# A change to a kernel

A Trainium2 kernel in Tile. Each change is traced through the code before it is run; then its result is given, and at the end why.

## The inputs

From the reference program:

~~~python
D_MODEL = 1024
BATCH = 1
SEQ = 1024
DEPTH = 1
N_MIXERS = 3
EPS = 1e-6
ATTN_GROUPS = ((128, 1), (512, 4), (2048, 16))
ATTN_N_GROUPS = len(ATTN_GROUPS)
ATTN_HEADS_PER_GROUP = 8
ATTN_HEAD_DIM = 64
ATTN_BLOCK = 128
ATTN_GROUP_WIDTH = ATTN_HEADS_PER_GROUP * ATTN_HEAD_DIM
ATTN_IN_WIDTH = ATTN_N_GROUPS * 3 * ATTN_GROUP_WIDTH
CONV_CHANNELS = D_MODEL
CONV_WIDTH = 31
HGRN_EXPAND = 128
HGRN_HEADS = D_MODEL // HGRN_EXPAND
HGRN_KEY_DIM = HGRN_HEADS * HGRN_EXPAND
HGRN_HEAD_V = D_MODEL // HGRN_HEADS
HGRN_VALUE_DIM = HGRN_HEADS * HGRN_HEAD_V
HGRN_CHUNK = 64
FFN_HIDDEN = 2816
FFN_CONV_WIDTH = 3
N_ATTN_LAYERS = len(range(0, DEPTH, N_MIXERS))
N_CONV_LAYERS = len(range(1, DEPTH, N_MIXERS))
N_HGRN_LAYERS = len(range(2, DEPTH, N_MIXERS))
kernel_name = "hybrid_dilated_attn_conformer_hgrn2_trunk"
_drawn_inputs = setup_inputs
def setup_inputs(seed: int = 0) -> dict:
    key = jax.random.key(seed)
    ks = iter(jax.random.split(key, 32))
    D = D_MODEL
    F2 = 2 * FFN_HIDDEN
    def nrm(shape, scale):
        return scale * jax.random.normal(next(ks), shape, jnp.float32)
    def gain(shape):
        return 1.0 + nrm(shape, 0.02)
    return {
        "x": nrm((BATCH, SEQ, D), 1.0),
        "mixer_norm": gain((DEPTH, D)),
        "ffn_norm": gain((DEPTH, D)),
        "attn_w_in": nrm((N_ATTN_LAYERS, D, ATTN_IN_WIDTH), D ** -0.5),
        "attn_q_gain": gain((N_ATTN_LAYERS, ATTN_N_GROUPS, ATTN_HEAD_DIM)),
        "attn_k_gain": gain((N_ATTN_LAYERS, ATTN_N_GROUPS, ATTN_HEAD_DIM)),
        "attn_w_out": nrm((N_ATTN_LAYERS, ATTN_GROUP_WIDTH, D), ATTN_GROUP_WIDTH ** -0.5),
        "conv_w_in": nrm((N_CONV_LAYERS, D, 2 * CONV_CHANNELS), D ** -0.5),
        "conv_b_in": nrm((N_CONV_LAYERS, 2 * CONV_CHANNELS), 0.02),
        "conv_dw_w": nrm((N_CONV_LAYERS, CONV_WIDTH, CONV_CHANNELS), CONV_WIDTH ** -0.5),
        "conv_dw_b": nrm((N_CONV_LAYERS, CONV_CHANNELS), 0.02),
        "conv_ln_g": gain((N_CONV_LAYERS, CONV_CHANNELS)),
        "conv_ln_b": nrm((N_CONV_LAYERS, CONV_CHANNELS), 0.02),
        "conv_w_out": nrm((N_CONV_LAYERS, CONV_CHANNELS, D), CONV_CHANNELS ** -0.5),
        "conv_b_out": nrm((N_CONV_LAYERS, D), 0.02),
        "hgrn_w_in": nrm((N_HGRN_LAYERS, D, 2 * HGRN_KEY_DIM + 2 * HGRN_VALUE_DIM), D ** -0.5),
        "hgrn_lb_logits": nrm((DEPTH, HGRN_KEY_DIM), 1.0),
        "hgrn_norm_g": gain((N_HGRN_LAYERS, HGRN_VALUE_DIM)),
        "hgrn_w_out": nrm((N_HGRN_LAYERS, HGRN_VALUE_DIM, D), HGRN_VALUE_DIM ** -0.5),
        "ffn_w_up": nrm((DEPTH, D, F2), D ** -0.5),
        "ffn_conv_w": nrm((DEPTH, FFN_CONV_WIDTH, F2), FFN_CONV_WIDTH ** -0.5),
        "ffn_conv_b": nrm((DEPTH, F2), 0.02),
        "ffn_w_down": nrm((DEPTH, FFN_HIDDEN, D), FFN_HIDDEN ** -0.5),
    }
def setup_inputs(seed=0):
    import zlib
    import numpy as np
    out = dict(_drawn_inputs(seed))
    spreads = {}
    factors = {'mixer_norm': 8.0,
     'ffn_norm': 3.78,
     'attn_q_gain': 8.0,
     'attn_k_gain': 8.0,
     'ffn_conv_b': 3.773}
    for name, (base, spread) in spreads.items():
        noise = np.random.default_rng([zlib.crc32(name.encode()), seed]).standard_normal(out[name].shape)
        drawn = base * np.exp(spread * noise) if base else spread * noise
        out[name] = __import__('jax').numpy.asarray(drawn.astype(out[name].dtype))
    for name, factor in factors.items():
        out[name] = (out[name] * factor).astype(out[name].dtype)
    return out
~~~

## The kernel

This version passes the check below. Parts that the changes do not touch are left out, as marked.

~~~python
from contextlib import ExitStack
import concourse.bass as bass
import concourse.tile as tile
from concourse import mybir
from concourse.masks import make_identity
from concourse._compat import with_exitstack
F32 = mybir.dt.float32
F32R = mybir.dt.float32r
I32 = mybir.dt.int32
AF = mybir.ActivationFunctionType
ALU = mybir.AluOpType
AX = mybir.AxisListType
PSUM = bass.MemoryType.PSUM
DRAM = bass.MemoryType.DRAM
P = 128
S = 1024
D = 1024
KT = D // P
NH = 8
DH = 64
GW = NH * DH
F = 2816
NF = F // P
EPS = 1e-6
NEG = -1e30
WA = 11
WB = 10
LA = 2
T = dict(v=2.6, vs=0.85, w=3.1, norm=-0.2, val=0.6, kept=3.2, scale=2.5, hT=4.2, hs=4.45, sc=6.45,
# ... lines 30 to 33 left out
def trunk(ctx: ExitStack, tc: tile.TileContext, x, mixer_norm, ffn_norm, w_in, q_gain, k_gain,
          w_out, w_up, conv_w, conv_b, w_down, out):
    nc = tc.nc
    const = ctx.enter_context(tc.tile_pool(name="const", bufs=1))
    ident = const.tile([P, P], F32, name="ident")
    make_identity(nc, ident)
    gbc = const.tile([P, D], F32, name="gbc")
    half = const.tile([P, 8], F32, name="half")
    nc.gpsimd.memset(half, -0.5)
    mask = const.tile([P, 2, 2, P], F32, name="mask")
    qpos = const.tile([P, 2], F32, name="qpos")
    mask2 = const.tile([P, P], F32, name="mask2")
    cw = const.tile([P, 4, 2 * NF], F32, name="cw")
# ... lines 47 to 52 left out
    gains = const.tile([P, 6], F32, name="gains")
    dram = ctx.enter_context(tc.tile_pool(name="dram", bufs=1, space=DRAM))
    ud = {(g, hf): dram.tile([S, 264], F32, name=f"ud{g}{hf}") for g in range(3) for hf in range(2)}
    od = dram.tile([S, GW], F32, name="od")
    small = ctx.enter_context(tc.tile_pool(name="small", bufs=4))
    def rstd(ss, n, count):
        t = small.tile([P, 8], F32, name="ms")
        r = small.tile([P, 8], F32, name="rs")
        nc.gpsimd.tensor_scalar(t[:, :n], ss, 1.0 / count, EPS, op0=ALU.mult, op1=ALU.add)
        nc.gpsimd.tensor_tensor(r[:, :n], t[:, :n], half[:, :n], op=ALU.pow)
        return r[:, :n]
    pw = tc.tile_pool(name="pw", bufs=1, side="left", reuse_waits="tile")
    AW = pw.__enter__()
    hh = AW.tile([P, KT + 1, S], F32R, name="hh")
    hl = AW.tile([P, KT + 1, S], F32R, name="hl")
    pa = tc.tile_pool(name="pa", bufs=1, side="right", reuse_waits="tile")
    A = pa.__enter__()
    pq = tc.tile_pool(name="pq", bufs=1, space=PSUM, side="left", reuse_waits="tile")
    PQ = pq.__enter__()
    ppa = tc.tile_pool(name="ppa", bufs=1, space=PSUM, side="right", reuse_waits="tile")
    PA = ppa.__enter__()
    class Normed:
        def __init__(self, i, xt):
            self.i, self.xt = i, xt
            self.n = A.tile([P, D], F32, name="xn", tag="sm", bufs=2)
            ss = small.tile([P, 1], F32, name="ss1")
            nc.scalar.activation(self.n, xt, AF.Square, accum_out=ss)
            self.r = rstd(ss, 1, D)
        def scale(self):
            nc.vector.scalar_tensor_tensor(self.n, self.xt, self.r, gbc, op0=ALU.mult, op1=ALU.mult)
        def turn(self, q):
            pt = PA.tile([P, 4, P], F32, name="xT", tag="s", bufs=2)
            for j in range(4):
                kt = 4 * q + j
                nc.tensor.transpose(pt[:, j], self.n[:, kt * P:(kt + 1) * P], ident)
            dst = (slice(None), slice(4 * q, 4 * q + 4), slice(self.i * P, (self.i + 1) * P))
            nc.scalar.copy(hh[dst], pt)
            nc.vector.tensor_sub(hl[dst], pt, hh[dst].bitcast(F32))
    slot0 = {2: 0, 1: 8, 0: 7}
    def toks(g, t, k, c):
        return t[:, (k + slot0[g]) % (KT + 1), c * P:(c + 1) * P]
    def reorder(g, k):
        for t, copy in ((hh, nc.scalar.copy if k % 2 else nc.vector.tensor_copy), (hl, nc.gpsimd.tensor_copy)):
# ... lines 96 to 101 left out
            else:
                src = src.rearrange("p (r b e c n) -> p b c e r n", r=4, b=2, e=2, c=4)
                dst = dst.rearrange("p (b c e r n) -> p b c e r n", r=4, b=2, e=2, c=4)
                for b in range(2):
                    for e in range(2):
                        copy(dst[:, b, :, e], src[:, b, :, e])
    def rows(g, t, c):
        t = t.rearrange("(n r) c -> r n c", r=8)
        if g == 0:
            return t[:, c * 16:(c + 1) * 16]
        if g == 1:
            r, b = divmod(c, 2)
            return t[r::4, b * 64:(b + 1) * 64]
        return t[c]
    units = [(2, 0), (2, 1), (1, 0), (1, 1), (0, 0), (0, 1)]
    last = {4: 0, 5: 1}
    Ws = {}
    def load_x(i):
        xt = A.tile([P, D], F32, name="xt", tag="wraw", bufs=4)
        nc.sync.dma_start(xt, rows(2, x, i))
        return xt
    raws = {}
    def load_raw(u, kt):
        g, hf = units[u]
        if u == 0 and kt in (3, 4):
            raw = A.tile([P, D], F32, name="raw0", tag="wraw", bufs=4)[:, :768]
            raw = raw.rearrange("p (t c) -> p t c", t=3)
        else:
            raw = AW.tile([P, 3, 256], F32, name="raw", bufs=3)
        src = w_in[kt * P:(kt + 1) * P, g * 3 * GW:(g + 1) * 3 * GW]
        nc.sync.dma_start(raw, src.rearrange("p (t c) -> p t c", t=3)[:, :, hf * 256:(hf + 1) * 256])
        raws[u, kt] = raw
    def load_w(u, kt):
        w = AW.tile([P, 2, 768], F32R, name="w", bufs=WA)
        rv = raws[u, kt].rearrange("p t c -> p (t c)")
        nc.scalar.copy(w[:, 0], rv)
        (nc.vector if kt in (0, 2, 4, 5, 7) else nc.gpsimd).tensor_sub(w[:, 1], rv, w[:, 0].bitcast(F32))
        Ws[u, kt] = w
    class Block:
        def __init__(self, u, n):
            self.u = u
            self.g, self.hf = units[u]
            self.c = n
            self.has_prev = n > 0 if self.g == 0 else self.g == 1 and n % 2 == 1
            self.prev = None
            self.pT, self.pt = {}, {}
        def project(self, k):
            if k == 0:
                self.qk = PQ.tile([P, 512], F32, name="qk", bufs=2)
            a, b = toks(self.g, hh, k, self.c), toks(self.g, hl, k, self.c)
            w = Ws[self.u, k]
            nc.tensor.matmul(self.qk, a, w[:, 0, :512], start=k == 0, stop=False)
            nc.tensor.matmul(self.qk, a, w[:, 1, :512], start=False, stop=False)
            nc.tensor.matmul(self.qk, b, w[:, 0, :512], start=False, stop=k == KT - 1)
        def project_v(self, k):
            if k == 0:
                self.vp = PA.tile([P, 256], F32, name="vp", bufs=1)
            a, b = toks(self.g, hh, k, self.c), toks(self.g, hl, k, self.c)
            w = Ws[self.u, k]
            nc.tensor.matmul(self.vp, a, w[:, 0, 512:], start=k == 0, stop=False)
            nc.tensor.matmul(self.vp, a, w[:, 1, 512:], start=False, stop=False)
            nc.tensor.matmul(self.vp, b, w[:, 0, 512:], start=False, stop=k == KT - 1)
        def norm(self):
            self.qn = A.tile([P, 8, DH], F32, name="qn", bufs=2)
            nc.scalar.activation(self.qn.rearrange("p h d -> p (h d)"), self.qk, AF.Square)
            ss = small.tile([P, 8], F32, name="ss8")
            nc.vector.tensor_reduce(ss, self.qn, axis=AX.X, op=ALU.add)
            self.r = rstd(ss, 8, DH)
        def scale(self):
            nc.vector.tensor_tensor(self.qn, self.qk.rearrange("p (h d) -> p h d", d=DH),
                                    self.r[:, :, None].to_broadcast([P, 8, DH]), op=ALU.mult)
        def values(self):
            self.v = v = A.tile([P, 4, 2, DH], F32R, name="v", bufs=4)
            vv = self.vp.rearrange("p (h d) -> p h d", h=4)
            nc.scalar.copy(v[:, :, 0], vv)
            nc.vector.tensor_sub(v[:, :, 1], vv, v[:, :, 0].bitcast(F32))
        def own(self, z, e):
            hd = slice(e * DH, (e + 1) * DH)
            if self.has_prev:
                return self.kT[hd, z, :, P:]
            return self.kT[hd, z].rearrange("p a (e k) -> p a e k", e=2)[:, :, e]
        def kept(self):
            self.kT = kT = A.tile([P, 2, 2, 2 * P], F32R, name="kT", bufs=2)
# ... lines 185 to 195 left out
        def heads_T(self):
            self.tr = PA.tile([P, 4, P], F32, name="tr", tag="tr", bufs=2)
            for j in range(4):
                nc.tensor.transpose(self.tr[:, j], self.qn[:, 2 * j:2 * j + 2], ident)
        def heads_split(self):
            g, tr = self.g, self.tr
            self.qT = qT = A.tile([P, 2, 2, P], F32R, name="qT", bufs=2)
# ... lines 203 to 216 left out
        def scores(self):
            self.lo = lo = 0 if self.has_prev else P
            self.nk = 2 if self.has_prev else 1
            sc = [PA.tile([P, 2, 2 * P], F32, name=f"s{e}", tag="s", bufs=2) for e in range(2)]
# ... lines 221 to 235 left out
        def softmax(self):
            g, hf, c, lo, src = self.g, self.hf, self.c, self.lo, self.src
            if self.u not in last:
                st = A.tile([P, 264], F32, name="ust", bufs=2)
            else:
                self.mt = A.tile([P, 3, 264], F32, name="mt", bufs=2)
# ... lines 242 to 245 left out
            self.sm = sm = A.tile([P, 4, 2 * P], F32, name="sm", tag="sm", bufs=2)
# ... lines 247 to 253 left out
        def weights_T(self, p):
            lo, nk = self.lo, self.nk
            self.pt[p] = pt = PA.tile([P, 2, nk, P], F32, name="pt", tag="tr", bufs=2)
            for e in range(2):
                for j in range(nk):
                    nc.tensor.transpose(pt[:, e, j], self.sm[:, 2 * p + e, lo + j * P:lo + (j + 1) * P],
                                        ident)
        def weights_split(self, p):
            nk, pt = self.nk, self.pt[p]
            self.pT[p] = pT = A.tile([P, 2, 2, nk, P], F32R, name="pT", tag="pt", bufs=2)
            nc.scalar.copy(pT[:, 0], pt)
            nc.vector.tensor_sub(pT[:, 1], pt, pT[:, 0].bitcast(F32))
        def attend(self, p):
            nk, pT = self.nk, self.pT[p]
            vs = (self.prev.v, self.v) if self.has_prev else (self.v,)
            if p == 0:
                self.uo = PA.tile([P, 4, 2, DH], F32, name="u", bufs=1)
# ... lines 271 to 278 left out
        def finish(self):
            g, hf, c, st, uo = self.g, self.hf, self.c, self.st, self.uo
            nc.vector.tensor_reduce(st[:, 0:256].rearrange("p (h d) -> p h d", h=4),
                                    uo.rearrange("p h z d -> p h d z"), axis=AX.X, op=ALU.add)
            if self.u in last:
                self.merge()
            else:
                nc.sync.dma_start(rows(g, ud[g, hf], c), st)
        def merge_weights(self):
            if self.u not in last:
                return
            mt = self.mt
            nm = small.tile([P, 4], F32, name="nm")
            neg, sums = mt[:, :, 256:260], mt[:, :, 260:264]
            nc.vector.tensor_reduce(nm, neg.rearrange("p g h -> p h g"), axis=AX.X, op=ALU.min)
            e = small.tile([P, 3, 4], F32, name="e")
            nc.vector.tensor_tensor(e, nm[:, None, :].to_broadcast([P, 3, 4]), neg, op=ALU.subtract)
            nc.scalar.activation(e, e, AF.Exp)
            z3 = small.tile([P, 3, 4], F32, name="z3")
            nc.gpsimd.tensor_tensor(z3, e, sums, op=ALU.mult)
            z = small.tile([P, 4], F32, name="z")
            nc.gpsimd.tensor_add(z, z3[:, 0], z3[:, 1])
            nc.gpsimd.tensor_add(z, z, z3[:, 2])
            self.e, self.z = e, z
        def merge_others(self):
            if self.u not in last:
                return
            mt = self.mt
            rz = small.tile([P, 4], F32, name="rz")
            nc.vector.reciprocal(rz, self.z)
            self.f = f = small.tile([P, 3, 4], F32, name="f")
            nc.gpsimd.tensor_tensor(f, self.e, rz[:, None, :].to_broadcast([P, 3, 4]), op=ALU.mult)
            self.o3 = o3 = [mt[:, gg, 0:256].rearrange("p (h d) -> p h d", h=4) for gg in range(2)]
            for gg in range(2):
                nc.gpsimd.tensor_tensor(o3[gg], o3[gg], f[:, gg, :, None].to_broadcast([P, 4, DH]),
                                        op=ALU.mult)
            nc.gpsimd.tensor_add(o3[0], o3[0], o3[1])
        def merge(self):
            hf = self.hf
            o = A.tile([P, 4, DH], F32, name="o", bufs=2)
            nc.vector.tensor_tensor(o, self.st[:, 0:256].rearrange("p (h d) -> p h d", h=4),
                                    self.f[:, 2, :, None].to_broadcast([P, 4, DH]), op=ALU.mult)
            nc.gpsimd.tensor_add(o, o, self.o3[0])
            nc.sync.dma_start(rows(self.g, od, self.c)[..., hf * 256:(hf + 1) * 256],
                              o.rearrange("p h d -> p (h d)"))
    plan = []
    def at(t, f, *args):
        plan.append((t, len(plan), f, args))
    xs = {}
    def get_x(i):
        xs[i] = load_x(i)
    def get_gain():
        nc.sync.dma_start(gbc, mixer_norm.to_broadcast([P, D]))
    def first(i):
        xs[i] = Normed(i, xs[i])
    def tp_gains():
        grow = A.tile([P, 4, P], F32, name="grow", tag="qn", bufs=2)[:6, 0]
        for t in range(2):
            nc.sync.dma_start(grow[0:3, t * DH:(t + 1) * DH], q_gain)
            nc.sync.dma_start(grow[3:6, t * DH:(t + 1) * DH], k_gain)
        tp = PA.tile([P, 512], F32, name="tp", tag="tr", bufs=2)
        nc.tensor.transpose(tp[:, :6], grow, ident[:6, :6])
        nc.vector.tensor_scalar(gains[:, 0:3], tp[:, 0:3], DH ** -0.5, None, op0=ALU.mult)
        nc.vector.tensor_copy(gains[:, 3:6], tp[:, 3:6])
    def make_masks():
        places = A.tile([P, 8, P], F32, name="kpos", tag="wraw", bufs=4)
        kpos, kint = places[:, 0:2], places[:, 2:4].bitcast(I32)
        nc.gpsimd.iota(kint[:, 0], pattern=[[1, 8], [8, 16]], base=0, channel_multiplier=0)
        nc.gpsimd.iota(kint[:, 1], pattern=[[1, 2], [2, 64]], base=0, channel_multiplier=0)
        nc.gpsimd.tensor_copy(kpos, kint)
        kp = PA.tile([P, 4, P], F32, name="kp", tag="tr", bufs=2)
        for g in range(2):
            nc.tensor.transpose(kp[:, g], kpos[:, g], ident)
        nc.vector.tensor_copy(qpos, kp[:, 0:2, 0])
        for g in range(2):
            for j, beyond in enumerate((ALU.is_lt, ALU.is_gt)):
                nc.vector.tensor_scalar(mask[:, g, j], kpos[:, g], qpos[:, g:g + 1], NEG, op0=beyond,
                                        op1=ALU.mult)
    blocks = [Block(u, n) for u in range(6) for n in range(8)]
    early = [(-20, -19.6, -19.35, -18), (-19.1, -17.8, -17.65, .5)]
    for i in range(8):
        t = early[i] if i < 2 else (8 * i - 12, 8 * i + T["xf"], 8 * i + T["xs"], 8 * i + T["xt"])
        at(t[0], get_x, i)
        at(t[1], first, i)
        at(t[2], lambda i: xs[i].scale(), i)
        at(t[3], lambda i: xs[i].turn(0), i)
# ... lines 365 to 371 left out
    SP = WA - KT
    for u in range(6):
        wt = {}
        for kt in range(KT):
            if u == 0:
                t = lead = (-19.5, -19.3, -19.2)[kt] if kt < 3 else -18 + .1 * kt
            elif kt < SP:
                t = 64 * u - 32 + T["wp"] + 4 * kt
                lead = t - 3
# ... lines 381 to 385 left out
            at(t, load_w, u, kt)
    for i, b in enumerate(blocks):
        b.prev = blocks[i - 1] if b.has_prev else None
        for k in range(KT):
            at(8 * i + k, b.project, k)
            at(8 * i + T["vs"] * k + T["v"], b.project_v, k)
        e = 8 * i + 8
        for name, (step, *args) in dict(
                norm=(b.norm,), val=(b.values,), kept=(b.kept,), scale=(b.scale,), hT=(b.heads_T,),
                hs=(b.heads_split,), sc=(b.scores,), sm=(b.softmax,), w0=(b.weights_T, 0),
                ws0=(b.weights_split, 0), w1=(b.weights_T, 1), ws1=(b.weights_split, 1),
                mw=(b.merge_weights,), a0=(b.attend, 0), a1=(b.attend, 1), mo=(b.merge_others,),
                fin=(b.finish,)).items():
            late = not b.has_prev and (T["bd"] if name in ("sc", "sm") else T["bh"] if name in ("hT", "hs") else 0)
            at(e + T[name] + late, step, *args)
    N = 8 * len(blocks)
    xd = dram.tile([S, D], F32, name="xd")
    gd = dram.tile([F, S], F32, name="gd")
    class M:
        wo, ol, oT, x1, n2, h, pt = {}, {}, {}, {}, {}, {}, {}
    def wide(name):
        return M.B.tile([P, D], F32, name=name, tag="wide", bufs=11)
    def ring(name, shape):
        return M.B.tile(shape, F32R, name=name, tag="ring", bufs=12)
    def load_wo(kt):
        M.wo[kt] = A.tile([P, D], F32, name="wraw", tag="wraw", bufs=4)
        nc.sync.dma_start(M.wo[kt], w_out[kt * P:(kt + 1) * P, :])
    def second_phase():
        nonlocal pw
        pw.__exit__(None, None, None)
        pw = tc.tile_pool(name="pb", bufs=1, side="left", reuse_waits="tile")
        M.B = pw.__enter__()
        nc.sync.dma_start(gbc, ffn_norm.to_broadcast([P, D]))
    def split(raw, name, eng):
        h, l = (ring(name + z, list(raw.shape)) for z in "hl")
        nc.scalar.copy(h, raw)
        eng.tensor_sub(l, raw, h.bitcast(F32))
        return h, l
    def split_wo(kt):
        M.wo[kt] = split(M.wo[kt], "wo", nc.gpsimd if kt == 1 else nc.vector)
    def load_x1(i):
        M.x1[i] = wide("x1")
        nc.sync.dma_start(M.x1[i], x[i * P:(i + 1) * P, :])
    def load_o(i):
        if i < 2:
            ol = A.tile([P, GW], F32, name="ol", tag="qn", bufs=2)
        else:
            ol = wide("ol")[:, :GW]
        nc.sync.dma_start(ol, od[i * P:(i + 1) * P, :])
        M.ol[i] = ol
    def turn_o(i):
        tr = PA.tile([P, 4, P], F32, name="otr", tag="vp", bufs=1)
        for j in range(4):
            nc.tensor.transpose(tr[:, j], M.ol[i][:, j * P:(j + 1) * P], ident)
        M.oT[i] = oT = ring("oT", [P, 2, 4, P])
        nc.scalar.copy(oT[:, 0], tr)
        nc.vector.tensor_sub(oT[:, 1], tr, oT[:, 0].bitcast(F32))
    def out_project(i, hf):
        y = PQ.tile([P, 512], F32, name="y", tag="qk", bufs=2)
        oT = M.oT[i]
        cs = slice(hf * 512, (hf + 1) * 512)
        for kt in range(4):
            wh, wl = M.wo[kt]
            nc.tensor.matmul(y, oT[:, 0, kt], wh[:, cs], start=kt == 0, stop=False)
            nc.tensor.matmul(y, oT[:, 0, kt], wl[:, cs], start=False, stop=False)
            nc.tensor.matmul(y, oT[:, 1, kt], wh[:, cs], start=False, stop=kt == 3)
        x1 = M.x1[i]
        nc.vector.tensor_add(x1[:, cs], x1[:, cs], y)
    def norm2(i):
        M.n2[i] = n = wide("xn")
        ss = small.tile([P, 1], F32, name="ss1")
        nc.scalar.activation(n, M.x1[i], AF.Square, accum_out=ss)
        r = rstd(ss, 1, D)
        nc.vector.scalar_tensor_tensor(n, M.x1[i], r, gbc, op0=ALU.mult, op1=ALU.mult)
        nc.sync.dma_start(xd[i * P:(i + 1) * P, :], M.x1[i])
    def turn2(i, q):
        if q == 0:
            M.h[i] = wide("h").rearrange("p (k t) -> p k t", t=P)
        M.pt[i, q] = pt = PA.tile([P, 4, P], F32, name="xT", tag="s", bufs=2)
        for j in range(4):
            kt = 4 * q + j
            nc.tensor.transpose(pt[:, j], M.n2[i][:, kt * P:(kt + 1) * P], ident)
        if q == 0 or i % 2 == 0:
            nc.scalar.copy(M.h[i][:, 4 * q:4 * q + 4], pt)
    def make_b1():
        M.b1 = [M.B.tile([P, 2, 4, 512], F32R, name=f"b1{z}", bufs=1) for z in range(2)]
    def make_bt():
        ppe = tc.tile_pool(name="pe", bufs=1, side="right", reuse_waits="tile")
        M.pe = ppe
        M.E = ppe.__enter__()
        M.bt = [M.E.tile([P, 5, 4, 512], F32R, name=f"bt{z}", bufs=1) for z in range(2)]
    def put(dst, src, eng):
        nc.scalar.copy(dst[0], src)
        eng.tensor_sub(dst[1], src, dst[0].bitcast(F32))
    def even(i):
        c = slice(i // 2 * P, (i // 2 + 1) * P)
        put([b[:, :, :, c] for b in M.b1], M.h[i].rearrange("p (a k) t -> p a k t", a=2), nc.gpsimd)
    def odd(i, step, eng=None):
        c = slice(i // 2 * P, (i // 2 + 1) * P)
        e, o = M.h[i - 1], M.h[i]
        e0, e1, o0, o1 = e[:, :4], e[:, 4:], o[:, :4], o[:, 4:]
        if step == 0:
            x0, x1 = M.pt[i, 0], M.pt[i, 1]
            nc.vector.tensor_sub(e0, x0, e0)
            nc.vector.tensor_sub(o0, x1, o0)
            nc.vector.tensor_sub(o1, x1, e0)
            put([b[:, 4, :, c] for b in M.bt], x1, nc.vector)
            nc.vector.tensor_sub(e1, e1, o1)
        elif step == 1:
            put([b[:, 0:2, :, c] for b in M.bt], e.rearrange("p (a k) t -> p a k t", a=2), eng)
        else:
            put([b[:, 2:4, :, c] for b in M.bt], o.rearrange("p (a k) t -> p a k t", a=2), eng)
    def conv_consts(step):
        if step == 0:
            M.crow = wide("crow").rearrange("p (k j) -> p k j", j=P)[:, :4]
            nc.sync.dma_start(M.crow[:2 * NF, 0:3], conv_w.rearrange("k (j p) -> j k p", p=P))
            nc.sync.dma_start(M.crow[:2 * NF, 3], conv_b.rearrange("o (j p) -> (o j) p", p=P))
            return
        cp = PA.tile([P, 4, 2 * NF], F32, name="cp", tag="tr", bufs=2)
        for k in range(4):
            nc.tensor.transpose(cp[:, k], M.crow[:2 * NF, k], ident[:2 * NF, :2 * NF])
        nc.vector.tensor_copy(cw, cp)
    class Pair:
        def __init__(self, n):
            self.n = n
            self.acc = {}
        def load(self):
            self.raw = []
            for j in (self.n, self.n + NF):
                r = wide("uraw").rearrange("p (k f) -> p k f", f=P)
                nc.sync.dma_start(r, w_up[:, j * P:(j + 1) * P].rearrange("(k p) f -> p k f", p=P))
                self.raw.append(r)
        def first(self):
            self.X = split(self.raw[0], "wx", nc.gpsimd)
        def sums(self, step):
            g, r = self.raw
            if step == 0:
                self.sy = s = wide("sy").rearrange("p (k f) -> p k f", f=P)
                nc.vector.tensor_add(s[:, :4], r[:, :4], r[:, 4:])
                nc.vector.tensor_sub(s[:, 4:], s[:, :4], g[:, :4])
            else:
                self.sz = s = wide("sz").rearrange("p (k f) -> p k f", f=P)
                nc.vector.tensor_sub(s[:, :4], g[:, 4:], self.sy[:, 4:])
                nc.vector.tensor_sub(s[:, 4:], g[:, :4], r[:, :4])
        def second(self):
            self.Y = split(self.sy, "wy", nc.gpsimd)
        def third(self):
            self.Z = split(self.sz, "wz", nc.gpsimd)
        def fourth(self):
            v = ring("wv", [P, 2, 4, P])
            put([v[:, 0], v[:, 1]], self.raw[1][:, 4:], nc.gpsimd)
            self.V = v[:, 0], v[:, 1]
        def product(self, p):
            W, s, (b, j), bank, begin = {
                1: ("X", 0, ("b1", 0), "a", True), 2: ("X", 4, ("b1", 1), "b", True),
                5: ("Y", 0, ("bt", 0), "c", True), 6: ("Y", 4, ("bt", 3), "a", False),
                3: ("Z", 0, ("bt", 4), "c", False), 7: ("Z", 4, ("bt", 2), "a", False),
                4: ("V", 0, ("bt", 1), "a", False)}[p]
            if begin:
                pool, tag, bufs = (M.PL, "b", 2) if bank == "b" or self.n == 0 and bank == "a" else (M.PR, bank, 3)
                self.acc[bank] = pool.tile([P, 512], F32, name="u" + bank, tag=tag, bufs=bufs)
            acc, w, a = self.acc[bank], getattr(self, W), getattr(M, b)
            for k in range(4):
                for n, (z, y) in enumerate(((0, 0), (0, 1), (1, 0))):
                    nc.tensor.matmul(acc, w[z][:, s + k], a[y][:, j, k], start=begin and k == 0 and n == 0,
                                     stop=k == 3 and n == 2, skip_group_check=True)
            self.evict(p)
        def part(self, name):
            return M.E.tile([P, 512], F32, name=name, tag="part", bufs=4)
        def evict(self, p):
            acc = self.acc
            if p == 1:
                self.p1 = self.part("p1")
                nc.scalar.copy(self.p1, acc["a"])
            elif p == 2:
                u = wide("ug")
                self.ug, self.g4 = u, u.rearrange("p (j e t) -> p e j t", e=2, t=P)
                nc.vector.tensor_add(self.g4[:, 0], self.four(self.p1), self.four(acc["b"]))
            elif p == 5:
                self.p5 = self.part("p5")
                nc.scalar.copy(self.p5, acc["c"])
            elif p == 6:
                self.u2 = self.part("u2")
                nc.scalar.copy(self.u2, acc["a"])
            elif p == 3:
                nc.vector.tensor_add(self.g4[:, 1], self.four(self.u2), self.four(acc["c"]))
            elif p == 7:
                u = wide("uu")
                self.uu, self.u4 = u, u.rearrange("p (j e t) -> p e j t", e=2, t=P)
                nc.vector.tensor_add(self.u4[:, 1], self.four(self.p5), self.four(acc["a"]))
            else:
                nc.scalar.copy(self.u4[:, 0], self.four(acc["a"]))
        @staticmethod
        def four(t):
            return t.rearrange("p (j t) -> p j t", t=P)
        def conv(self, up):
            u, j = (self.uu, self.n + NF) if up else (self.ug, self.n)
            c = wide("c")
            nc.scalar.activation(c, u, AF.Identity, scale=cw[:, 2, j:j + 1], bias=cw[:, 3, j:j + 1])
            for k in (1, 2):
                nc.vector.scalar_tensor_tensor(c[:, k:], u[:, :S - k], cw[:, 2 - k, j:j + 1], c[:, k:],
                                               op0=ALU.mult, op1=ALU.add)
            if up:
                self.cu = c
            else:
                self.cg = c
        def silu(self):
            nc.scalar.activation(self.cg, self.cg, AF.Silu)
        def gate(self):
            nc.vector.tensor_mul(self.cu, self.cg, self.cu)
            nc.sync.dma_start(gd[self.n * P:(self.n + 1) * P, :], self.cu)
    pairs = [Pair(n) for n in range(NF)]
    at(N + 1.05, second_phase)
    at(N + 1.06, make_b1)
    for kt in range(4):
        at(N - 12, load_wo, kt)
        at(N + T[f"so{kt}"], split_wo, kt)
    order = [0, 1, 2, 3, 4, 6, 5, 7]
    for p, i in enumerate(order):
        t = N + T["t0"] + 6 * p
        at(t - 8 if i < 2 else t - 7, load_o, i)
# ... lines 607 to 615 left out
        if i % 2 == 0:
            at(t + 12.2, even, i)
        elif i < 5:
            at(t + 9.35, odd, i, 0)
            at(t + 14.6, odd, i, 1, nc.gpsimd)
            at(t + 14.7, odd, i, 2, nc.vector)
    t = N + T["t0"] + 42
    at(N + 15, lambda: pa.__exit__(None, None, None))
    at(N + 15.1, make_bt)
    at(t - 20, conv_consts, 0)
    at(t - 12, conv_consts, 1)
    at(t - 10, pairs[0].load)
    at(t - 3, pairs[0].first)
    at(t + 3, pairs[1].load)
    def left_banks():
        pq.__exit__(None, None, None)
        M.pl = tc.tile_pool(name="pl", bufs=1, space=PSUM, side="left", reuse_waits="tile")
        M.PL = M.pl.__enter__()
    at(t + 6.4, left_banks)
    ET = mybir.EngineType
    ctx.enter_context(tc.manual_schedule(engines={ET.PE, ET.Activation, ET.DVE, ET.Pool}))
    for _, _, f, args in sorted(plan, key=lambda x: x[:2]):
        f(*args)
    raws = {}
    def load_down(m):
        h, f = divmod(m, NF)
        w, g = wide("draw"), wide("graw")[:, :512]
        nc.sync.dma_start(w, w_down[f * P:(f + 1) * P, :])
        nc.sync.dma_start(g, gd[f * P:(f + 1) * P, h * 512:(h + 1) * 512])
        raws[m] = w, g
    ready = {}
    def split_down(m):
        w, g = raws.pop(m)
        gs = ring("g", [P, 2, 512])
        put([gs[:, 0], gs[:, 1]], g, nc.vector)
        ready[m] = gs, split(w, "wd", nc.gpsimd)
    def down(acc, m, i, first, last):
        gs, (wh, wl) = ready[m]
        ts = slice(i * P, (i + 1) * P)
        for o in range(2):
            y, cs = acc[i, o], slice(o * 512, (o + 1) * 512)
            nc.tensor.matmul(y, gs[:, 0, ts], wh[:, cs], start=first, stop=False)
            nc.tensor.matmul(y, gs[:, 0, ts], wl[:, cs], start=False, stop=False)
            nc.tensor.matmul(y, gs[:, 1, ts], wh[:, cs], start=False, stop=last)
    p0, p1, p2 = pairs[:3]
    odd(5, 0)
    p1.first()
    p0.product(1)
    p0.product(2)
    p2.load()
# ... lines 666 to 668 left out
    odd(7, 0)
    ppa.__exit__(None, None, None)
    M.pr = tc.tile_pool(name="pr", bufs=1, space=PSUM, side="right", reuse_waits="tile")
    M.PR = M.pr.__enter__()
    odd(5, 2, nc.gpsimd)
    p1.product(1)
    p2.first()
    p1.product(2)
    p0.sums(0)
    p0.second()
    odd(7, 1, nc.vector)
    p2.product(1)
    odd(7, 2, nc.gpsimd)
    p0.sums(1)
    p2.product(2)
    p0.third()
    p0.product(5)
    p0.fourth()
    p1.sums(0)
    p0.product(6)
    p1.second()
    p1.sums(1)
    p0.product(3)
    p0.conv(False)
    p1.third()
    p0.product(7)
    p0.silu()
    p1.product(5)
    p0.product(4)
    p1.fourth()
    p0.conv(True)
    pairs[3].load()
    p1.product(6)
    p2.sums(0)
    p0.gate()
    p2.second()
    p1.product(3)
    p2.sums(1)
    p1.product(7)
    p1.conv(False)
    p2.third()
    p1.silu()
    p2.product(5)
    p1.product(4)
    p1.conv(True)
    p2.fourth()
    p2.product(6)
    pairs[3].first()
    p1.gate()
    p2.product(3)
    pairs[3].sums(0)
    p2.product(7)
    p2.conv(False)
    pairs[3].sums(1)
    for n in range(3, NF + 1):
        old, p, new = pairs[n - 1], *((pairs + [None] * 3)[n:n + 2])
        if p:
            p.product(1)
            p.second()
        if new:
            new.load()
        old.silu()
        old.product(4)
        old.conv(True)
        if p is None:
            split_down(1)
            old.gate()
            break
        p.product(2)
        p.third()
        if not new:
            load_down(0)
        p.product(5)
        old.gate()
        p.fourth()
        if not new:
            load_down(1)
        p.product(6)
        if new:
            new.first()
        else:
            split_down(0)
            load_down(2)
        p.product(3)
        if new:
            new.sums(0)
        p.product(7)
        p.conv(False)
        if new:
            new.sums(1)
    AHEAD, TAIL = 3, 3
    for h in range(2):
        acc = {}
        for n, (i, o) in enumerate([(i, o) for i in range(4) for o in range(2)]):
            pool, tag, bufs = (M.PL, "b", 2) if n < 2 else (M.PR, "ac"[n % 2], 3)
            acc[i, o] = pool.tile([P, 512], F32, name="y", tag=tag, bufs=bufs)
        for f in range(NF):
            m = h * NF + f
            if m + AHEAD < 2 * NF:
                load_down(m + AHEAD)
            if m + AHEAD - 1 < 2 * NF:
                split_down(m + AHEAD - 1)
            if f == NF - 4:
                xt = []
                for i in range(4):
                    xt.append(wide("x2"))
                    r = (4 * h + i) * P
                    nc.sync.dma_start(xt[i], xd[r:r + P, :])
            if f < NF - TAIL:
                for i in range(4):
                    down(acc, m, i, f == 0, False)
        for i in range(4):
            for f in range(NF - TAIL, NF):
                down(acc, h * NF + f, i, False, f == NF - 1)
            r = (4 * h + i) * P
            for o in range(2):
                cs = slice(o * 512, (o + 1) * 512)
                nc.vector.tensor_add(xt[i][:, cs], xt[i][:, cs], acc[i, o])
                if h == 1 and i == 3:
                    nc.sync.dma_start(out[r:r + P, cs], xt[i][:, cs])
            if h == 0 or i < 3:
                nc.sync.dma_start(out[r:r + P, :], xt[i])
    for p in (M.pr, M.pl, M.pe, pw):
        p.__exit__(None, None, None)
_INS = ["x", "mixer_norm", "ffn_norm", "attn_w_in", "attn_q_gain", "attn_k_gain", "attn_w_out",
        "ffn_w_up", "ffn_conv_w", "ffn_conv_b", "ffn_w_down"]
_SQUEEZE = {"x", "attn_w_in", "attn_q_gain", "attn_k_gain", "attn_w_out", "ffn_w_up", "ffn_conv_w",
            "ffn_w_down"}
def kernel(**inputs):
    import numpy as np
    import concourse.bacc as bacc
    from concourse.bass_utils import run_bass_kernel_spmd
    nc = bacc.Bacc("TRN2", target_bir_lowering=False, num_devices=1, dynamic_dma_scratch_size=1024)
    arrays, args = {}, []
    for name in _INS:
# ... lines 804 to 808 left out
        args.append(nc.dram_tensor(f"in_{name}", a.shape, mybir.dt.from_np(a.dtype),
                                   kind="ExternalInput").ap())
    o = nc.dram_tensor("out", (S, D), F32, kind="ExternalOutput").ap()
    with tile.TileContext(nc) as tc:
        trunk(tc, *args, o)
    r = run_bass_kernel_spmd(nc, [arrays], core_ids=[0])
    return r.results[0]["out"].reshape(1, S, D)
~~~

## The check

Each version is built for the chip and then run in the instruction-level simulator with its race detector on. The run must end, and the outputs must be finite and agree with the reference within bounds. A version can fail by a data race, a semaphore race, a deadlock, NaN or inf, wrong values, a read of memory that it has not written, or a refusal by the build. The simulator fills memory that was never written with NaN and refuses most reads of bytes that still belong to an earlier tile. Tile gives a tile its slot at its first write; tiles of one tag take their slots in the order in which the code first writes them, while other ready work may be reordered; a deadlock over slots is found when the kernel is built. The race detector takes semaphore waits and drains, with what follows from them, as order. Queue order serves between TensorE's matmuls and transposes, except in the row-tile case below; on another engine it does not order a compute instruction's write after an earlier compute instruction's read, whatever the distance. It also counts as data races, when nothing orders them, two engines on one PSUM bank and 32-partition quadrant, reads included; two matmuls from different row tiles of one tiling mode into one bank and quadrant; and two Pool instructions in which different Q7 cores both read or both write the same 16 partitions, the cores being counted from each operand's start partition. A wait on an engine's compute instruction covers its earlier compute instructions. Most reads of SBUF or PSUM bytes last written under another tensor's name are refused, padding included.

## Change 1, to the kernel above

~~~diff
--- before.py
+++ after.py
@@ -400,11 +400,14 @@
             at(e + T[name] + late, step, *args)
     N = 8 * len(blocks)
     xd = dram.tile([S, D], F32, name="xd")
-    gd = dram.tile([F, S], F32, name="gd")
+    gd = {name: dram.tile([F // 2, w], F32, name="gd" + name)
+          for name, w in dict(e=512, o=S, s=S, s3=512, s4=512).items()}
     class M:
         wo, ol, oT, x1, n2, h, pt = {}, {}, {}, {}, {}, {}, {}
     def wide(name):
-        return M.B.tile([P, D], F32, name=name, tag="wide", bufs=11)
+        return M.B.tile([P, D], F32, name=name, tag="wide", bufs=9)
+    def held(name):
+        return M.B.tile([P, D], F32, name=name, tag="held", bufs=2)
     def ring(name, shape):
         return M.B.tile(shape, F32R, name=name, tag="ring", bufs=12)
     def load_wo(kt):
@@ -430,7 +433,7 @@
         if i < 2:
             ol = A.tile([P, GW], F32, name="ol", tag="qn", bufs=2)
         else:
-            ol = wide("ol")[:, :GW]
+            ol = held("ol")[:, :GW]
         nc.sync.dma_start(ol, od[i * P:(i + 1) * P, :])
         M.ol[i] = ol
     def turn_o(i):
@@ -452,7 +455,7 @@
         x1 = M.x1[i]
         nc.vector.tensor_add(x1[:, cs], x1[:, cs], y)
     def norm2(i):
-        M.n2[i] = n = wide("xn")
+        M.n2[i] = n = held("xn")
         ss = small.tile([P, 1], F32, name="ss1")
         nc.scalar.activation(n, M.x1[i], AF.Square, accum_out=ss)
         r = rstd(ss, 1, D)
@@ -460,7 +463,7 @@
         nc.sync.dma_start(xd[i * P:(i + 1) * P, :], M.x1[i])
     def turn2(i, q):
         if q == 0:
-            M.h[i] = wide("h").rearrange("p (k t) -> p k t", t=P)
+            M.h[i] = (held if i == 7 else wide)("h").rearrange("p (k t) -> p k t", t=P)
         M.pt[i, q] = pt = PA.tile([P, 4, P], F32, name="xT", tag="s", bufs=2)
         for j in range(4):
             kt = 4 * q + j
@@ -468,7 +471,9 @@
         if q == 0 or i % 2 == 0:
             nc.scalar.copy(M.h[i][:, 4 * q:4 * q + 4], pt)
     def make_b1():
-        M.b1 = [M.B.tile([P, 2, 4, 512], F32R, name=f"b1{z}", bufs=1) for z in range(2)]
+        M.pb1 = tc.tile_pool(name="b1", bufs=1, side="left", reuse_waits="tile")
+        b1 = M.pb1.__enter__()
+        M.b1 = [b1.tile([P, 2, 4, 512], F32R, name=f"b1{z}", bufs=1) for z in range(2)]
     def make_bt():
         ppe = tc.tile_pool(name="pe", bufs=1, side="right", reuse_waits="tile")
         M.pe = ppe
@@ -509,6 +514,7 @@
         def __init__(self, n):
             self.n = n
             self.acc = {}
+            self.rows = slice(n // 2 * P, (n // 2 + 1) * P)
         def load(self):
             self.raw = []
             for j in (self.n, self.n + NF):
@@ -580,7 +586,7 @@
             return t.rearrange("p (j t) -> p j t", t=P)
         def conv(self, up):
             u, j = (self.uu, self.n + NF) if up else (self.ug, self.n)
-            c = wide("c")
+            c = held("c") if up else wide("c")
             nc.scalar.activation(c, u, AF.Identity, scale=cw[:, 2, j:j + 1], bias=cw[:, 3, j:j + 1])
             for k in (1, 2):
                 nc.vector.scalar_tensor_tensor(c[:, k:], u[:, :S - k], cw[:, 2 - k, j:j + 1], c[:, k:],
@@ -593,7 +599,25 @@
             nc.scalar.activation(self.cg, self.cg, AF.Silu)
         def gate(self):
             nc.vector.tensor_mul(self.cu, self.cg, self.cu)
-            nc.sync.dma_start(gd[self.n * P:(self.n + 1) * P, :], self.cu)
+            if self.n % 2 == 0:
+                nc.sync.dma_start(gd["e"][self.rows], self.cu[:, :512])
+            else:
+                nc.sync.dma_start(gd["o"][self.rows], self.cu)
+        def outer(self, step):
+            if self.n % 2 == 0:
+                return
+            e, o = pairs[self.n - 1].cu, self.cu
+            a, b = gbc[:, :512], gbc[:, 512:]
+            s3 = mask.rearrange("p a b c -> p (a b c)")
+            if step == 0:
+                nc.vector.tensor_add(a, e[:, 512:], o[:, 512:])
+                nc.vector.tensor_sub(s3, e[:, :512], e[:, 512:])
+                nc.sync.dma_start(gd["s3"][self.rows], s3)
+            else:
+                nc.vector.tensor_sub(b, a, e[:, :512])
+                nc.vector.tensor_sub(o[:, :512], o[:, :512], b)
+                nc.sync.dma_start(gd["s"][self.rows], gbc)
+                nc.sync.dma_start(gd["s4"][self.rows], o[:, :512])
     pairs = [Pair(n) for n in range(NF)]
     at(N + 1.05, second_phase)
     at(N + 1.06, make_b1)
@@ -636,27 +660,71 @@
     ctx.enter_context(tc.manual_schedule(engines={ET.PE, ET.Activation, ET.DVE, ET.Pool}))
     for _, _, f, args in sorted(plan, key=lambda x: x[:2]):
         f(*args)
-    raws = {}
+    NK = NF // 2
+    steps = [(p, k) for p in (1, 2, 6, 5, 7, 3, 4) for k in range(NK)]
+    G, W, ready = {}, {}, {}
+    gsrc = {1: ("e", 0), 2: ("o", 0), 6: ("s", 512), 5: ("s", 0), 7: ("s3", 0), 3: ("s4", 0), 4: ("o", 512)}
+    def quarter(name, k, pool):
+        W[name, k] = w = pool.tile([P, 512], F32, name="w" + name, bufs=NK)
+        r, c = (2 * k + int(name[1]) - 1) * P, (int(name[2]) - 1) * 512
+        nc.sync.dma_start(w, w_down[r:r + P, c:c + 512])
     def load_down(m):
-        h, f = divmod(m, NF)
-        w, g = wide("draw"), wide("graw")[:, :512]
-        nc.sync.dma_start(w, w_down[f * P:(f + 1) * P, :])
-        nc.sync.dma_start(g, gd[f * P:(f + 1) * P, h * 512:(h + 1) * 512])
-        raws[m] = w, g
-    ready = {}
-    def split_down(m):
-        w, g = raws.pop(m)
+        p, k = steps[m]
+        if p == 1:
+            quarter("B11", k, M.RL)
+        name, c = gsrc[p]
+        G[m] = g = wide("graw")[:, :512]
+        nc.sync.dma_start(g, gd[name][k * P:(k + 1) * P, c:c + 512])
+        if p == 2:
+            quarter("B21", k, M.RR)
+            quarter("B12", k, M.RR)
+        elif p == 6:
+            quarter("B22", k, M.RR)
+    def split_down(m, eng=None):
+        eng = eng or nc.vector
+        p, k = steps[m]
+        if p == 6:
+            W["T2", k] = M.RR.tile([P, 512], F32, name="wT2", bufs=NK)
+            nc.vector.tensor_sub(W["T2", k], W["B22", k], W["B11", k])
+        elif p == 7:
+            nc.vector.tensor_sub(W["B12", k], W["B22", k], W["B12", k])
+        elif p == 4:
+            nc.vector.tensor_sub(W["T2", k], W["B21", k], W["T2", k])
+        ws = ring("wd", [P, 2, 512])
+        put([ws[:, 0], ws[:, 1]], W[{1: "B11", 2: "B21", 6: "T2", 5: "B11", 7: "B12", 3: "B22", 4: "T2"}[p], k], eng)
         gs = ring("g", [P, 2, 512])
-        put([gs[:, 0], gs[:, 1]], g, nc.vector)
-        ready[m] = gs, split(w, "wd", nc.gpsimd)
-    def down(acc, m, i, first, last):
-        gs, (wh, wl) = ready[m]
+        put([gs[:, 0], gs[:, 1]], G.pop(m), nc.vector)
+        ready[m] = gs, ws
+        if p == 2:
+            nc.vector.tensor_sub(W["B11", k], W["B12", k], W["B11", k])
+    def down(m, i):
+        (p, k), (gs, ws) = steps[m], ready[m]
+        y = acc[p in (2, 5, 3), i]
         ts = slice(i * P, (i + 1) * P)
-        for o in range(2):
-            y, cs = acc[i, o], slice(o * 512, (o + 1) * 512)
-            nc.tensor.matmul(y, gs[:, 0, ts], wh[:, cs], start=first, stop=False)
-            nc.tensor.matmul(y, gs[:, 0, ts], wl[:, cs], start=False, stop=False)
-            nc.tensor.matmul(y, gs[:, 1, ts], wh[:, cs], start=False, stop=last)
+        f = k == 0 and p in (1, 2, 5)
+        for n, (z, w) in enumerate(((0, 0), (0, 1), (1, 0))):
+            nc.tensor.matmul(y, gs[:, z, ts], ws[:, w], start=f and n == 0, stop=k == NK - 1 and n == 2,
+                             skip_group_check=True)
+    X = {}
+    ends = {1: (0, (0, 0), False), 2: (1, 1, True), 6: (0, (0, 1), False), 5: (1, (1, 1), False),
+            7: (0, 5, True), 3: (1, 6, True), 4: (0, (1, 0), True)}
+    def quadrant(a, i):
+        r, c = ends[a][1]
+        return slice((4 * r + i) * P, (4 * r + i + 1) * P), slice(c * 512, (c + 1) * 512)
+    def load_x2(p, i):
+        if p == 6:
+            X[p, i] = x = M.RL.tile([P, 512], F32, name="x6", bufs=4)
+        else:
+            if i % 2 == 0:
+                X[p] = held("x2")
+            X[p, i] = x = X[p][:, i % 2 * 512:(i % 2 + 1) * 512]
+        nc.sync.dma_start(x, xd[quadrant(p, i)])
+    def sum_up(p, i):
+        b, a, done = ends[p]
+        a = a if isinstance(a, int) else p
+        nc.vector.tensor_add(X[a, i], X[a, i], acc[b, i])
+        if done:
+            nc.sync.dma_start(out[quadrant(a, i)], X[a, i])
     p0, p1, p2 = pairs[:3]
     odd(5, 0)
     p1.first()
@@ -715,6 +783,7 @@
     p2.product(6)
     pairs[3].first()
     p1.gate()
+    p1.outer(0)
     p2.product(3)
     pairs[3].sums(0)
     p2.product(7)
@@ -727,19 +796,24 @@
             p.second()
         if new:
             new.load()
+        pairs[n - 2].outer(1)
         old.silu()
         old.product(4)
         old.conv(True)
         if p is None:
-            split_down(1)
+            split_down(1, nc.gpsimd)
             old.gate()
             break
         p.product(2)
         p.third()
         if not new:
+            M.pb1.__exit__(None, None, None)
+            M.rl = tc.tile_pool(name="rl", bufs=1, side="left", reuse_waits="tile")
+            M.RL = M.rl.__enter__()
             load_down(0)
         p.product(5)
         old.gate()
+        old.outer(0)
         p.fourth()
         if not new:
             load_down(1)
@@ -747,7 +821,7 @@
         if new:
             new.first()
         else:
-            split_down(0)
+            split_down(0, nc.gpsimd)
             load_down(2)
         p.product(3)
         if new:
@@ -756,39 +830,36 @@
         p.conv(False)
         if new:
             new.sums(1)
-    AHEAD, TAIL = 3, 3
-    for h in range(2):
-        acc = {}
-        for n, (i, o) in enumerate([(i, o) for i in range(4) for o in range(2)]):
-            pool, tag, bufs = (M.PL, "b", 2) if n < 2 else (M.PR, "ac"[n % 2], 3)
-            acc[i, o] = pool.tile([P, 512], F32, name="y", tag=tag, bufs=bufs)
-        for f in range(NF):
-            m = h * NF + f
-            if m + AHEAD < 2 * NF:
-                load_down(m + AHEAD)
-            if m + AHEAD - 1 < 2 * NF:
-                split_down(m + AHEAD - 1)
-            if f == NF - 4:
-                xt = []
-                for i in range(4):
-                    xt.append(wide("x2"))
-                    r = (4 * h + i) * P
-                    nc.sync.dma_start(xt[i], xd[r:r + P, :])
-            if f < NF - TAIL:
-                for i in range(4):
-                    down(acc, m, i, f == 0, False)
-        for i in range(4):
-            for f in range(NF - TAIL, NF):
-                down(acc, h * NF + f, i, False, f == NF - 1)
-            r = (4 * h + i) * P
-            for o in range(2):
-                cs = slice(o * 512, (o + 1) * 512)
-                nc.vector.tensor_add(xt[i][:, cs], xt[i][:, cs], acc[i, o])
-                if h == 1 and i == 3:
-                    nc.sync.dma_start(out[r:r + P, cs], xt[i][:, cs])
-            if h == 0 or i < 3:
-                nc.sync.dma_start(out[r:r + P, :], xt[i])
-    for p in (M.pr, M.pl, M.pe, pw):
+    M.pe.__exit__(None, None, None)
+    M.rr = tc.tile_pool(name="rr", bufs=1, side="right", reuse_waits="tile")
+    M.RR = M.rr.__enter__()
+    AHEAD, LEAD, TAIL = 5, 2, 3
+    acc = {}
+    for n, (b, i) in enumerate([(b, i) for b in range(2) for i in range(4)]):
+        pool, tag, bufs = (M.PL, "b", 2) if n < 2 else (M.PR, "ac"[n % 2], 3)
+        acc[b, i] = pool.tile([P, 512], F32, name="y", tag=tag, bufs=bufs)
+    load_down(3)
+    load_down(4)
+    for m, (p, k) in enumerate(steps):
+        if m + AHEAD < len(steps):
+            load_down(m + AHEAD)
+        if m + LEAD < len(steps):
+            split_down(m + LEAD)
+        if m in (1, 2):
+            pairs[-1].outer(m - 1)
+        if k == NK - 4 and p in (1, 6, 5, 4):
+            for i in range(4):
+                load_x2(p, i)
+        if m > NK and 1 <= k <= 4:
+            sum_up(steps[m - NK][0], k - 1)
+        if m < len(steps) - TAIL:
+            for i in range(4):
+                down(m, i)
+    for i in range(4):
+        for n in range(len(steps) - TAIL, len(steps)):
+            down(n, i)
+        sum_up(4, i)
+    for p in (M.pr, M.pl, M.rr, M.rl, pw):
         p.__exit__(None, None, None)
 _INS = ["x", "mixer_norm", "ffn_norm", "attn_w_in", "attn_q_gain", "attn_k_gain", "attn_w_out",
         "ffn_w_up", "ffn_conv_w", "ffn_conv_b", "ffn_w_down"]
~~~

### Trace

1. The hunks, in diff order.
 - `gd` becomes five DRAM tiles: e, o, s, s3, s4.
 - Tag "wide" goes from 11 to 9 slots. A new tag "held" gets 2 slots of 4 KiB.
 - `ol` (i ≥ 2), `xn`, `h` of i = 7, `c` of the up half and later `x2` move to "held".
 - `make_b1` opens its own left pool, "b1".
 - `gate` stores by parity. `outer` forms sums in `gbc`, `mask` and `o`.
 - The down projection becomes seven products of 11 steps with new pools `rl` and `rr`, tiles `wB11`..`wT2`, `x6`, and accumulators `acc[b, i]`.
 - `p1.outer(0)`, `pairs[n - 2].outer(1)` and `old.outer(0)` are inserted, and the final loop is rewritten.

2. Is the product algebra right?
 - `outer` gives a = e[512:]+o[512:] (S1), s3 = e[:512]-e[512:] (S3), b = S1-e[:512] (S2) and o[:512]-b (S4).
 - Weights: after p 2, `W["B11"]` holds B12-B11. At p 6, T2 = B22-(B12-B11). At p 7, B12 becomes B22-B12. At p 4, T2 becomes B21-T2, the negative of the usual fourth factor.
 - Bank set 0 holds P1, then +P6, +P7, -P4. Set 1 holds P2, then restarts at p 5 and takes +P3.
 - `ends` adds P1 and P2 to quadrant (0,0); P1+P6 and P5+P3 to (0,1); P5 and P1+P6+P7 to (1,1); and P1+P6+P7-P4 to (1,0). These are the four right quadrants.

3. Do the sums read a bank set while it accumulates something else? Products alternate sets: 1(0), 2(1), 6(0), 5(1), 7(0), 3(1), 4(0). At m=12 (p=2, k=1) `sum_up(1, 0)` reads set 0 while set 1 accumulates. At m=26 (p=6, k=4) `sum_up(2, 3)` reads set 1, and the restart comes at m=33. At m=70 `sum_up(3, 3)` is the last before the tail. The matmul flag `f` is true at k=0 of p 1, 2 and 5 only, one group per bank, so no partial sum is cleared.

4. Space. "wide"+"held" is 9+2 = 11 slots, the old 44 KiB. `b1` is 2*16 = 32 KiB as before. `rl` takes 11*2 + 4*2 = 30 KiB, below the 32 KiB of b1. `rr` takes 4*22 = 88 KiB, against 80 + 8 = 88 KiB for `pe`. Neither side grows.

5. Names and bounds. Rows of `gd` run to 11*128 = 1408 = F//2. `quarter` reaches row (20+1)*128+128 = 2816 = F. Each row block of a `gd` part is written before its reader in code order: "s" and "s4" of the last pair at m=2, and their k=10 reads come at m=27 or later. `mask` and `gbc` have had their last attention and norm2 reads by the time `outer` overwrites them.

6. Held slots. `ol`(p+2) is loaded at t_p+5 and turned before t_p+12, while an `xn` lives between its norm and turn2; the exact times are partly left out. At the end `h` of 7 takes one slot and is read last by `odd(7, 2)`. `cu` of p0 comes at `p0.conv(True)`, later. Pair n-2's `cu` is last read by `outer(1)`, traced just ahead of `old.conv(True)`, which leaves two live. `x2` at m=7 follows `pairs[-1].outer(1)` at m=2. No cycle appears in this tag.

7. Do nine "wide" slots cover the manual sequence after the plan? Tiles that go through `wide(...)`: `h` for i<7, `uraw` (two per pair), `sy`, `sz`, `ug`, `uu`, `cg`. At `odd(5, 0)`: h4, h5, h6 and the raws of pairs 0 and 1 make 7. `p0.product(2)` runs `u = wide("ug")`, giving 8. `p2.load()` wants two more, 10 in all; its second DMA must wait for h4 or h5. `odd(5, 2, ...)` frees h5, and step 1 of odd 5 is not printed but needs no new wide tile by its code. So this place can clear.

8. Next trips. Once h4 and h5 are gone: h6, six raws and ug0 are 8. `p1.product(2)` takes ug1: 9, full. Then `p0.sums(0)` does `self.sy = s = wide("sy")`, a tenth. Which of the nine can be released first?
 - h6 is last read by `odd(7, 1, nc.vector)`, which is traced after `sums(0)`.
 - raw0[0] and raw0[1] are read by `p0.sums(1)`. The raws of pairs 1 and 2 are read by their own `sums`, later.
 - ug0 and ug1 are held until their `conv(False)`.
 In the old code h7 sat in "wide" too: 11 tiles in 11 slots, an exact fit. The change removes one tile from the tag and two slots. DVE is in `manual_schedule`, so its `tensor_add` into sy would wait for a DVE subtract behind it.

9. Could the odd(7, 1) work be moved ahead, since it allocates no wide tile? Grant it: h6 is freed and sy0 takes its slot. Live: six raws, ug0, ug1, sy0, again nine. Then `p0.sums(1)` asks for `wide("sz")`.
 - sy0 is an operand: `tensor_sub(s[:, :4], g[:, 4:], self.sy[:, 4:])`. Here `g` is raw0[0], and raw0[1] is read in the second line and again in `fourth`. None can be free before sz is written.
 - Raws of pairs 1 and 2 wait for their own `sums`, whose `sy` tiles come after sz in the tag's order.
 - ug0 waits for `p0.product(3)`, which reads Z, made from sz. ug1 waits for `p1.product(3)`, further on.
 All nine holders depend on the tenth in the order written, so moving the odd(7, 1) work ahead does not by itself open the cycle. With 11 slots this point held 10 and fitted.

10. Can the unprinted lines 666-668 alter this? They are unchanged by the diff, and both `sums` calls of p0 and every reader listed above are printed later than them. They cannot end the life of raw, ug or sy tiles that later printed lines still read.

11. Weighing. The algebra, banks, pool sizes and DRAM names close. The certain fault is the tag "wide": ten tiles must be alive at once at `sz` (and at `sy` in code order) against nine slots, while the "held" slot that could help is another tag's. It is met on every schedule, before any value is computed, since the build finds slot deadlocks. The forecast is a deadlock reported at build time.

Verdict before the run: it deadlocks (chance of passing: 5 in 100).

### Result

The version deadlocked.

~~~text
DeadlockException: Deadlock detected!
Tile sy_7778 (needed by I-7779, InstTensorTensor from kernel.py::530) is waiting for a slot of tag 'wide' of pool 'pb' (bufs=9); all of that tag's slots are held by h_7591, ug_7712, ug_7776, uraw_7493, uraw_7495, uraw_7645, uraw_7647, uraw_7714, uraw_7716.
If the tiles on a line above must be live at the same time, raise bufs= for their tag or give some of them another tag.
  line 883, in kernel: with tile.TileContext(nc) as tc:
~~~

## Trying a fix

Steps 8 and 9 found it: `sy_7778` is pair 0's `sy`, and the nine holders are `h6`, `ug0`, `ug1` and six `uraw`. Either nine-slot tie breaks if `sy0` leaves tag "wide"; "held" has the slot that `xn` of 7 gave up.

~~~diff
--- before.py
+++ after.py
@@ -527,5 +527,5 @@
             g, r = self.raw
             if step == 0:
-                self.sy = s = wide("sy").rearrange("p (k f) -> p k f", f=P)
+                self.sy = s = (wide if self.n else held)("sy").rearrange("p (k f) -> p k f", f=P)
                 nc.vector.tensor_add(s[:, :4], r[:, :4], r[:, 4:])
                 nc.vector.tensor_sub(s[:, 4:], s[:, :4], g[:, :4])
~~~

"held" then carries `h` of 7 and `sy0`, both last read before `p0.conv(True)` wants a slot. In "wide", `odd(7, 1, nc.vector)` frees `h6`, so `sz0` is the ninth; after `sums(1)` frees `uraw` 0, `ug2` is again the ninth, and so is `sz1` later. Both fits are exact. The down projection has not been built yet and could hide a second fault, but its banks and slots recount cleanly. Chance of passing: 85 in 100.

The patched version passed the check.

The passing run confirms the cause and shows that no further fault that the check can find was hidden; the patched version was not run on a chip. The patch cures the fault for the check. The nine-slot tag is kept, but "held" loses the spare slot that it had between `xn` of 7 and `p0.conv(True)`. Printing `odd(7, 1, nc.vector)` earlier would not be enough, by step 9.

## Why change 1 failed

A tile waits for a slot of its tag until a holder's last access, and a holder cannot end before the request is met if that access is written after the waiting tile's first write on the same engine under `manual_schedule`, or itself depends on the waiting tile. The rule comes from the message and the build's slot rule. Before the change eleven slots protected these lines: with `h` of 7 in the tag too there were ten holders, and `sy` fitted as the eleventh.

On a chip. The build stops while the instructions are being ordered, so no program exists and nothing reaches a chip.

The trace in hindsight. The forecast before the first run was right, and the cause was the real one. Step 8 decided it. Step 9's count at `sz` goes beyond the message; in the patched version `sy` of pair 0 is in "held", so that second point is gone too. Step 7's list of "wide" tiles leaves out `x1` and `crow`, none of which is among the message's holders, and `graw`, which is first requested after the point that fails. False in step 6: that pair n-2's `cu` is last read by `outer(1)` of pair n-2 holds only for odd n-2; an even pair's `outer` returns at once, and its `cu` is last read by the next pair's `outer(1)`. The passing run settles that "held" has no cycle, even with `sy` of pair 0 added, and that the sums, names and spaces of steps 2 to 5 hold in the simulator.

To carry over. When a change lowers the `bufs` of a shared tag and moves some of its tiles elsewhere, count the live tiles at every allocation left in that tag, in code order, against the new number, and note which holder's last read is written after the request.
